# A change to a kernel

A Trainium2 kernel in raw Bass. Each change is traced through the code before it is run; then its result is given, and at the end why.

## The inputs

From the reference program:

~~~python
D_MODEL = 2048
BATCH = 1
SEQ = 256
DEPTH = 1
N_HEADS_ATTN = 8
HEAD_DIM = 128
N_IDX_HEADS = 16
IDX_DIM = 64
TOPK_MAX = 256
Q_BLOCK = 128
N_RET_HEADS = 8
RET_QK_DIM = 128
RET_V_DIM = 256
RET_CHUNK = 128
N_MEM = 256
N_MEM_HEADS = 4
MEM_HEAD_DIM = 256
D_FF = -(-8 * D_MODEL // (3 * 256)) * 256
ROPE_THETA = 10000.0
EPS = 1e-6
N_BRANCHES = 3
A_WIDTH = N_HEADS_ATTN * HEAD_DIM
IDX_Q_WIDTH = N_IDX_HEADS * IDX_DIM
RET_QK_WIDTH = N_RET_HEADS * RET_QK_DIM
RET_V_WIDTH = N_RET_HEADS * RET_V_DIM
MEM_WIDTH = N_MEM_HEADS * MEM_HEAD_DIM
COL_SIZES = (A_WIDTH, A_WIDTH, A_WIDTH, IDX_Q_WIDTH, IDX_DIM, N_IDX_HEADS,
             RET_QK_WIDTH, RET_QK_WIDTH, RET_V_WIDTH, RET_V_WIDTH, MEM_WIDTH, N_BRANCHES * D_MODEL)
COL_SPLITS = tuple(sum(COL_SIZES[:i + 1]) for i in range(len(COL_SIZES) - 1))
IN_COLS = sum(COL_SIZES)
DEPTH_2 = 2
N_A = DEPTH_2 // 2
N_B = DEPTH_2 - N_A
SSM_WIDTH = D_MODEL
SSM_GROUP = 16
SSM_GROUPS = SSM_WIDTH // SSM_GROUP
N_KV = 4
def setup_inputs(seed=0):
    out = dict(first_inputs(seed))
    for name, value in second_inputs(seed + 1).items():
        if name != "x":
            out[name + "_2"] = value
    return out
def setup_inputs(seed=0):
    import zlib
    import numpy as np
    out = dict(_drawn_inputs(seed))
    spreads = {}
    factors = {'g_mem': 6.442,
     'norm_g_2': 8.0,
     'mod_b_2': 8.0,
     'ssm_lam_re_2': 64.0,
     'ssm_lam_im_2': 3.712,
     'ssm_log_step_2': 4.01,
     'ssm_b_re_2': 5.117,
     'ssm_b_im_2': 4.981,
     'ssm_c_re_2': 5.218,
     'ssm_c_im_2': 5.082,
     'ssm_w_glu_2': 3.71,
     'ssm_b_glu_2': 8.0,
     'kv_norm_g_2': 8.0,
     'kv_mod_b_2': 8.0,
     'cmp_pe_2': 8.0,
     'cmp_w1_2': 2.725,
     'cmp_b1_2': 34.723,
     'cmp_b2_2': 64.0,
     'final_norm_g_2': 8.162}
    for name, (base, spread) in spreads.items():
        noise = np.random.default_rng([zlib.crc32(name.encode()), seed]).standard_normal(out[name].shape)
        drawn = base * np.exp(spread * noise) if base else spread * noise
        out[name] = __import__('jax').numpy.asarray(drawn.astype(out[name].dtype))
    for name, factor in factors.items():
        out[name] = (out[name] * factor).astype(out[name].dtype)
    return out
~~~

## The kernel

This version passes the check below. Parts that the changes do not touch are left out, as marked.

~~~python
from contextlib import ExitStack
import concourse.bass as bass
import numpy as np
from concourse import mybir
F32 = mybir.dt.float32
F32R = mybir.dt.float32r
I32 = mybir.dt.int32
ALU = mybir.AluOpType
ACT = mybir.ActivationFunctionType
AX = mybir.AxisListType.X
P = 128
S = 256
D = 2048
TT = S // P
# ... lines 15 to 36 left out
MOD_RUNS = [(("mq", "ik", "iq", "rq", "rk", "rv", "aq", "ak"), (0, 1)), (("mix",), (3, 4)), (("ff0", "fo0"), (5, 6)), (("ff1",), (2,)),
# ... lines 38 to 40 left out
PHASES = [
    ("mk", 8, 4), ("mv", 8, 4), ("mq", 8, 8), ("ik", 1, 2), ("iq", 8, 8), ("rq", 8, 8), ("rk", 8, 8), ("rv", 16, 8),
    ("aq", 8, 8), ("ak", 8, 8), ("av", 8, 4), ("rg", 16, 8), ("mix", 80, 48), ("wo", 16, 8),
    ("ff0", 2 * FF_PARTS[0], FF_PARTS[0]), ("fo0", FF_PARTS[0], 8), ("ff1", 2 * FF_PARTS[1], FF_PARTS[1]),
# ... lines 45 to 90 left out
FFN_FROM, FFN_TO = POS[("unit", "ff0", 0)], POS[("unit", "ff1", 2 * FF_PARTS[1] - 1)] + 1
# ... lines 92 to 105 left out
SSM_CHUNKS, PAIRS = D // P, 4
SSM_B, SSM_C = PAIRS * 2 * P, 2 * P
# ... lines 108 to 111 left out
SSM_RAW_DMAS = PAIRS + 2
# ... lines 113 to 118 left out
S5_PAIRS = SSM_CHUNKS * PAIRS
# ... lines 120 to 234 left out
FFN = [between(spread("ff0"), FF0), between(spread("fo0"), {1: turns_of(FF_GROUPS[0] - 1)}),
       between(spread("ff1"), FF1), between(spread("fo1"), {1: turns_of(sum(FF_GROUPS) - 1)})]
# ... lines 237 to 288 left out
def program(nc, A, out, x_kept):
    with ExitStack() as ctx:
# ... lines 291 to 364 left out
        back_q = [area(80 + 4 * k, 1024).rearrange("p (q a c) -> p q a c", q=PAIRS, a=2) for k in range(2)]
        cos_t = [area(88 + 6 * b, 1024).rearrange("p (q a c) -> p q a c", q=PAIRS, a=2) for b in range(2)]
        sin_t = [area(92 + 6 * b, 512).rearrange("p (q c) -> p q c", q=PAIRS) for b in range(2)]
# ... lines 368 to 370 left out
        fall = area(108, 512).rearrange("p (q c) -> p q c", q=PAIRS)
        rot = [work[:, 2 * k:2 * k + 2, :].rearrange("p a (q c) -> p q a c", q=PAIRS) for k in range(2)]
# ... lines 373 to 375 left out
        raw_w = [ssm_raw[:, 512 + 256 * b:768 + 256 * b].rearrange("p (k q c) -> p k q c", k=2, q=PAIRS) for b in range(2)]
        raw_tmp = [ssm_raw[:, 1024 + 256 * k:1280 + 256 * k] for k in range(2)]
        ssm_kept = nc.dram_tensor("ssm_kept", (SSM_CHUNKS, P, 1024), F32, kind="Internal").ap()
        a_wide = nc.dram_tensor("a_wide", (SSM_CHUNKS, P, 256), F32, kind="Internal").ap()
        frac_kept = nc.dram_tensor("frac_kept", (SSM_CHUNKS, P, 512), F32, kind="Internal").ap()
        turns_t, near_t = (work[:, 5 + k, :].rearrange("p (q c) -> p q c", q=PAIRS) for k in range(2))
        frac_t, whole_t = (early[:, 512 * k:512 * k + 512].rearrange("p (q c) -> p q c", q=PAIRS) for k in range(2))
# ... lines 383 to 388 left out
        def kept(cc):
            return kept_later[cc % 3] if cc else kept_first
        def ssm_b(cc, s):
            return kept(cc)[:, 256 - 256 * s:512 - 256 * s].rearrange("p (a n) -> p a n", a=2)
        def ssm_w(cc):
            return kept(cc)[:, 512:1024].rearrange("p (k q c) -> p k q c", k=4, q=PAIRS)
        def kept_landed(cc):
            return ssm_landed[cc % 3], 16 * (cc // 3 + 1)
# ... lines 397 to 455 left out
        ssm_landed = [sem(f"ssm_in{b}_landed") for b in range(3)]
        ssm_prepared, ssm_u_ready = (sem("ssm_" + n) for n in ("prep", "u"))
        a_kept, raw_landed, raw_kept = sem("ssm_a_kept"), sem("ssm_raw_landed"), sem("ssm_raw_kept")
        direct_cleared, ssm_skipped = sem("ssm_direct_cleared"), sem("ssm_skipped")
        fracs_kept, ssm_frac, ssm_trig, ssm_fall = (sem("ssm_" + n) for n in ("fracs_kept", "frac_landed", "trig", "fall"))
        ssm_in_done, ssm_prod, ssm_back, ssm_direct, ssm_y = (
# ... lines 462 to 466 left out
        consts_made, res_squares = sem("consts_made"), sem("res_squares")
# ... lines 468 to 486 left out
        def multiplied(phase, u):
            return units_done, 2 * POS[("unit", phase, u)] + 2
# ... lines 489 to 500 left out
        def ffn_place(phase, u):
            c = u // 8
            group = c + (phase == "ff1") * FF_GROUPS[0]
# ... lines 504 to 525 left out
        def _(sp):
# ... lines 527 to 534 left out
            def stored(g, h):
                kind, name, u = PLAN[g] if g < UNITS else (None, None, None)
                if kind != "unit" or name not in ("ff0", "ff1"):
# ... lines 538 to 567 left out
        def _(pe):
# ... lines 569 to 653 left out
            def n_unit(phase, u, x, kg, groups, b, i=None, per=0, uses=0):
# ... lines 655 to 657 left out
                for h in range(2):
                    slot = cut_half(phase, u, h, i, per)
                    for kk in range(h * KG // 2, (h + 1) * KG // 2):
                        for w in operand[phase](kg * KG + kk) if u == kg and phase in operand else []:
                            pe.wait_ge(*w)
                        for t in range(TT):
                            for n, (part, w) in enumerate(((0, hi), (0, ring), (1, hi))):
                                cols = w[:, slot, kk * CHUNK:(kk + 1) * CHUNK]
                                if phase in ("ff0", "ff1"):
# ... lines 667 to 695 left out
            N_LHS = {"mv": memT, "av": hT, "rv": hT, "rg": hT, "wo": mixT, "ff0": h2T, "ff1": h2T, "fo0": actT, "fo1": actT, "so": zT,
# ... lines 697 to 721 left out
            def plain_unit(phase, u):
# ... lines 723 to 731 left out
                elif phase in ("ff0", "ff1"):
# ... lines 733 to 761 left out
            def side(step):
# ... lines 763 to 893 left out
                elif kind == "turn_act":
                    part = step[1] // 2 >= FF_GROUPS[0]
                    _, b, made = ffn_place(("ff0", "ff1")[part], 8 * (step[1] // 2 - part * FF_GROUPS[0]))
# ... lines 897 to 986 left out
            def prepare(cc):
# ... lines 988 to 991 left out
                mm.then_inc(ssm_prepared, 1)
            def inputs(cc):
# ... lines 994 to 1000 left out
                for part in range(2):
                    for s, b in enumerate((ssm_b(cc, 0), ssm_b(cc, 1))):
                        for q in range(PAIRS):
# ... lines 1004 to 1007 left out
            def direct_terms(cc):
                bank = free_bank(y_bank(cc - 1))
                pe.wait_ge(*emptied(prep_bank(cc)))
                for m in range(2):
                    for q in range(PAIRS):
# ... lines 1013 to 1016 left out
            def outputs(cc):
                bank = free_bank(y_bank(cc))
                pe.wait_ge(ssm_back, cc + 1)
                for k in range(2):
                    for q in range(PAIRS):
# ... lines 1022 to 1025 left out
                for k in range(2):
                    for q in range(PAIRS):
                        mm = pe.matmul(bank[32 * q:32 * q + 32, 1:HS], ssm_w(cc)[:, 2 + k, q, :],
                                       back_q[0][:, q, k, 0:HS - 1], start=False, stop=(k == 1))
                mm.then_inc(ssm_y, 1)
# ... lines 1031 to 1036 left out
            for cc in range(SSM_CHUNKS):
                if cc + 1 < SSM_CHUNKS:
                    t_unit("su", cc + 1, h3T, own_bank=su_bank(cc + 1))
                if cc + 2 < SSM_CHUNKS:
                    prepare(cc + 2)
                t_unit("sz", cc, h3T, own_bank=sz_bank(cc))
                if cc + 1 < SSM_CHUNKS:
# ... lines 1044 to 1050 left out
        def _(act):
# ... lines 1052 to 1100 left out
            def local(step):
# ... lines 1102 to 1131 left out
                elif step[0] == "few_cut":
                    w, m, top_part, _ = few_w[step[1]]
                    act.wait_ge(late_landed, 16)
                    act.wait_ge(*multiplied("kvn", 7))
# ... lines 1136 to 1172 left out
            def square(phase, c, t):
                n = (phase == "fo1") * 4 * TT + TT * c + t
                if n:
                    act.wait_ge(res_squares, n)
                at = 32 + 4 * t + c
                act.activation(work[:, TMP[0], :], y[:, t, c * CHUNK:(c + 1) * CHUNK], ACT.Square,
                               accum_out=stat[:, at:at + 1]).then_inc(res_squares, 1)
            def wo_square(c, t):
                b = B0["wo"] + 2 * c + t
                if c or t:
                    act.wait_ge(res_squares, TT * c + t)
                act.activation(work[:, TMP[0], :], stream_bank(b), ACT.Square,
                               accum_out=stat[:, 32 + 4 * t + c:33 + 4 * t + c]).then_inc(res_squares, 1)
            def last_of_wo(t):
                act.wait_ge(*((first_tile_done, ENDS["wo"]) if t == 0 else multiplied("wo", 15)))
# ... lines 1188 to 1191 left out
            def keep_gate(n):
                piece = PIECES.index(("s5_gate", "nsa_gate")[n])
                act.wait_ge(*read(SIDE[("mod_turn", piece)]))
                act.dma_start(x_kept[n, :].rearrange("(k p) -> p k", p=P), modv[:, piece, :],
                              allow_slow_non_contiguous=True).then_inc(gate_kept, 16)
# ... lines 1197 to 1199 left out
            def wide_copy(phase, pair, dst):
                act.wait_ge(*multiplied(phase, 2 * pair + 1))
# ... lines 1202 to 1215 left out
            def unit(phase, u):
# ... lines 1217 to 1229 left out
                elif phase in T_DST and u % 2:
                    act.wait_ge(*multiplied(phase, u))
                    copy_bank(phase, u // 2, both(T_DST[phase], u // 2), ACT.Silu if phase == "sz" else ACT.Copy)
                elif phase == "ik":
                    act.wait_ge(*multiplied(phase, u))
# ... lines 1235 to 1240 left out
                elif phase in N_DST and u % 4 == 3:
                    act.wait_ge(*multiplied(phase, u))
# ... lines 1243 to 1249 left out
                elif phase == "rg" and u % 4 == 3:
                    act.wait_ge(*multiplied(phase, u))
# ... lines 1252 to 1256 left out
                elif phase == "wo" and u % 4 == 3 and u < 15:
                    c = u // 4
                    act.wait_ge(*multiplied(phase, u))
                    for t in range(TT):
                        wo_square(c, t)
                elif phase == "mix" and u % MIX_HALF + 1 in MIX_GATES:
                    m = 6 * (u // MIX_HALF) + MIX_GATES.index(u % MIX_HALF + 1)
                    b = B0["mix"] + 4 * m
                    act.wait_ge(*multiplied(phase, u))
# ... lines 1266 to 1269 left out
                elif phase in ("ff0", "ff1") and u % 8 == 3:
                    group, b, made = ffn_place(phase, u)
                    act.wait_ge(*multiplied(phase, u))
# ... lines 1273 to 1278 left out
                elif phase == "fo0" and (u + 1) % (FF_PARTS[0] // KG) == 0:
                    act.wait_ge(*multiplied(phase, u))
# ... lines 1281 to 1288 left out
                elif phase == "glu" and u % 2:
                    act.wait_ge(*multiplied(phase, u))
# ... lines 1291 to 1295 left out
                elif phase == "kvt" and u % 2 and u >= 8:
                    act.wait_ge(*multiplied(phase, u))
                    copy_bank(phase, u // 2, both(ksT if u < 12 else kwT, (u // 2) % 2))
                elif phase == "kvn" and u % 4 == 3:
                    act.wait_ge(*multiplied(phase, u))
# ... lines 1301 to 1306 left out
                elif phase == "nz" and u % 4 == 3:
                    c = u // 4
                    if c == 6:
                        keep_gate(1)
                    act.wait_ge(*multiplied(phase, u))
# ... lines 1312 to 1366 left out
                    if a >= 2:
                        act.wait_ge(*written(SIDE[VALUES[a - 2]]))
                    width = {"cmp_turn": 2 * P, "mem_turn": 2 * S}.get(kind, LOW)
                    act.activation(work[:, probT[a % 2], 0:width], side_bank(n)[:, 0:width], ACT.Copy).then_inc(done, 1)
                elif kind == "turn_act":
                    act.wait_ge(*written(n))
                    act.activation(r32(act_tiles(actT[0], step[1])), side_bank(n), ACT.Copy).then_inc(rounded, 1)
                elif kind in ("mem_values", "att_values", "turn_y", "turn_mix", "turn_o"):
                    j = step[1]
                    act.wait_ge(*written(n))
                    dst = {"mem_values": o_cT, "att_values": o_aT, "turn_y": o_bT, "turn_mix": mixT, "turn_o": oT}[kind][0]
                    if kind == "att_values":
                        act.activation(r32(dst[:, j, :]), side_bank(n)[:, 0:S], ACT.Copy).then_inc(rounded, 1)
                    else:
                        act.activation(r32(both(dst, j)), side_bank(n), ACT.Copy).then_inc(rounded, 1)
                    if kind == "mem_values" and j == N_MEM - 1:
                        act.dma_start(decay, A["decay"].rearrange("p (h t) -> p h t", h=N_RET)).then_inc(decay_landed, 16)
                elif kind == "ret_values" and step[1] == N_RET - 1:
                    act.wait_ge(ret_var, 1)
                    act.activation(stat[:, 48:64], stat[:, 48:64], ACT.Sqrt).then_inc(ret_root, 1)
                elif kind == "mem_row":
                    act.wait_ge(*written(n))
                    act.activation(mem_factor_row, side_bank(n)[:, 0:S], ACT.Copy).then_inc(done, 1)
                elif kind == "mod_sum":
                    act.wait_ge(*written(n))
                    act.activation(sums_of(step[1])[:, 0:CHUNK], side_bank(n), ACT.Copy).then_inc(done, 1)
                elif kind == "s5_rows":
                    act.wait_ge(*written(n))
                    act.activation(aT, side_bank(n)[0:64, 0:2 * P], ACT.Copy).then_inc(done, 1)
                    act.wait_ge(*read(n))
                    act.dma_start(a_wide.rearrange("c (q r) n -> (c q) r n", r=32),
                                  aT.unsqueeze(1).broadcast_to([64, 32, 2 * P])).then_inc(a_kept, 16)
                elif kind == "cmp_hidden":
                    act.wait_ge(*written(n))
                    act.activation(hid[:, step[1], :], side_bank(n)[:, 0:NKV * N_CMP], ACT.Gelu_apprx_tanh).then_inc(done, 1)
                elif kind == "cmp_out" and step[1] == 0:
                    act.wait_ge(*written(n))
                    act.activation(kcT, side_bank(n)[:, 0:NKV * N_CMP], ACT.Identity, bias=b2_col).then_inc(done, 1)
                elif kind == "ngate":
                    act.wait_ge(*written(n))
                    act.activation(few[kind][0:3 * NQ, :], side_bank(n)[0:3 * NQ, 0:S], ACT.Copy).then_inc(done, 1)
                elif kind == "ngate_back":
                    act.wait_ge(*written(n))
                    act.activation(gates.rearrange("p t n -> p (t n)"), side_bank(n)[:, 0:TT * 3 * NQ],
                                   ACT.Sigmoid).then_inc(done, 1)
            def steps(todo):
                for step in todo:
                    for x in visited(step):
                        cut(POS[x] + LEAD)
                    if step[0] == "unit":
                        unit(step[1], step[2])
                    elif step[0] in LOCAL:
                        if step[0] != "mod":
                            local(step)
                    else:
                        side(step)
            def branch_root(n, t):
                act.wait_ge(res_mean, TT * n + t + 1)
                act.activation(stat[:, 40 + t:41 + t], stat[:, 40 + t:41 + t], ACT.Sqrt).then_inc(res_root, 1)
            act.wait_ge(consts_made, CONSTS_MADE)
            act.wait_ge(consts_landed, 32)
            act.activation(c_act[:, :], vecs[:, V["c"], :], ACT.Silu).then_inc(act_ready, 1)
            load_root_table()
            cut(0, halves_=(0,))
            steps(MIXER[:KT // 4])
            act.dma_start(x_in, A["x"].rearrange("(t p) n -> p t n", p=P)).then_inc(x_landed, 16)
            act.dma_start(pos_i, A["positions"].broadcast_to([P, S])).then_inc(pos_landed, 16)
            act.dma_start(s5_raw, A["s5_raw"]).then_inc(s5_raw_landed, 16)
            cut(0, halves_=(1,))
            steps(MIXER[KT // 4:KT // 2])
            cut(1)
            act.wait_ge(tables_landed, 32)
            steps(MIXER[KT // 2:])
            steps(MIX)
            act.wait_ge(*written(SIDE[("mod_turn", MIX_PIECE + 1)]))
            act.dma_start(xr, A["x"].rearrange("(t p) n -> p t n", p=P)).then_inc(x_again_landed, 16)
            act.dma_start(row, A["g_post_mix"].broadcast_to([P, D])).then_inc(rows_landed, 16)
            act.wait_ge(raw_kept, 16 * SSM_CHUNKS)
            steps(OUT)
            first_branch()
# ... lines 1447 to 1454 stand in the diff
                bank = stream_bank(prep_bank(cc))
# ... lines 1456 to 1473 stand in the diff
                col = s5[:, S_MAG2, PAIRS * cc:PAIRS * cc + PAIRS].unsqueeze(2).broadcast_to([P, PAIRS, HS - 1])
                act.activation(fall[:, :, 1:HS], col, ACT.Copy).then_inc(ssm_fall, 1)
            def inputs_turned(cc):
                last = cc == SSM_CHUNKS - 1
                b = su_bank(cc)
                act.wait_ge(*multiplied("su", cc))
                if cc >= 2:
                    act.wait_ge(*emptied(y_bank(cc - 2)))
                act.activation(ssm_u[cc % 2], by_parity(stream_bank(b)[:, 0:S]), ACT.Copy).then_inc(ssm_u_ready, 1)
                act.wait_ge(ssm_u_ready, cc + 1)
                act.nop().then_inc(evacuated[b % 4], 2 if last else 1)
            def direct_block(cc):
                act.wait_ge(ssm_direct, cc + 1)
                act.wait_ge(*((ssm_skipped, cc) if cc else (direct_cleared, 1)))
                small = stream_bank(y_bank(cc - 1))[:, 256:288]
                for q in range(PAIRS):
                    rows = slice(32 * q, 32 * q + 32)
                    ins = act.activation(direct[rows, rows], small[rows, :], ACT.Copy)
                    if q < PAIRS - 1:
                        did(ins)
                ins.then_inc(evacuated[y_bank(cc - 1) % 4], 1)
            def gelus(first, end):
# ... lines 1496 to 1525 stand in the diff
                    inputs_turned(cc + 1)
# ... lines 1527 to 1534 stand in the diff
                if cc + 1 < SSM_CHUNKS:
                    falls(cc + 1)
                if cc in GELU_AT and cc < SSM_CHUNKS - 1:
                    gelus(*GELU_AT[cc])
            act.wait_ge(ssm_y, SSM_CHUNKS)
            act.wait_ge(ssm_gelu, len(GELU_AT) - 1)
            for q in range(4):
                if q == 3:
                    gelus(*GELU_AT[SSM_CHUNKS - 1])
                    act.wait_ge(ssm_gelu, len(GELU_AT))
                act.activation(r32(yT[0][:, 4 * q:4 * q + 4, :]), uT[:, 4 * q:4 * q + 4, :], ACT.Copy).then_inc(y_hi, 1)
            load_gate(0)
            steps(S5_GLU + S5_OUT)
            act.dma_start(early[:, 0:LATE], A["late"]).then_inc(late_landed, 16)
            steps(NSA)
            load_gate(1)
            act.dma_start(final_row, A["final_norm_g"].broadcast_to([P, D])).then_inc(final_row_landed, 16)
            steps(NSA_OUT)
        @block.vector
        def _(dve):
            did = Steps(dve, dve_steps)
            def then(ins):
                did(ins)
                did.wait()
            def rms_scale(tag, t):
                n_norm, parts = NORMS[tag], NORM_PARTS[tag]
                by_tile = parts if tag in ("x1", "x2") else 1
                dve.wait_ge(norm_squares, SQUARES[tag] - (TT - 1 - t) * by_tile)
                then(dve.tensor_reduce(stat[:, t:t + 1], stat[:, 32 + 4 * t:32 + 4 * t + parts], AX, ALU.add))
                dve.tensor_scalar(stat[:, 2 + t:3 + t], stat[:, t:t + 1], 1.0 / D, EPS, ALU.mult, ALU.add).then_inc(norm_mean, 1)
                dve.wait_ge(norm_root, TT * n_norm + t + 1)
                then(dve.reciprocal(stat[:, 4 + t:5 + t], stat[:, 2 + t:3 + t]))
            def rms(tag, src, dst, t):
                rms_scale(tag, t)
                for c in range(D // CHUNK):
                    cols = slice(c * CHUNK, (c + 1) * CHUNK)
                    dve.tensor_scalar(dst[:, t, cols], src[:, t, cols], stat[:, 4 + t:5 + t], None,
                                      ALU.mult).then_inc(norm_scaled, 1)
            def angles():
                dve.wait_ge(pos_landed, 16)
                then(dve.tensor_copy(rope_pos, pos_i))
                for w in range(2):
                    r, k = rope_ang[w], rope_k
                    then(dve.tensor_scalar(r, rope_pos, freq[:, w:w + 1], None, ALU.mult))
                    then(dve.tensor_scalar(k, r, 1.0 / TURN, ROUND, ALU.mult, ALU.add))
                    then(dve.tensor_scalar(k, k, -ROUND, None, ALU.add))
                    then(dve.scalar_tensor_tensor(out=r, in0=k, scalar=-TURN_HI, in1=r, op0=ALU.mult, op1=ALU.add))
                    then(dve.scalar_tensor_tensor(out=r, in0=k, scalar=-TURN_LO, in1=r, op0=ALU.mult, op1=ALU.add))
                    dve.tensor_scalar(r, r, -PI, PI, ALU.max, ALU.min).then_inc(ang_ready, 1)
                    dve.wait_ge(ang_ready, w + 1)
            def s5_states():
                lr, li, dt, w_, e_, a_, b_, c_ = (s5_raw[:, 0, :], s5_raw[:, 1, :], s5_dt, s5_tmp[0], s5_tmp[1], s5_tmp[2],
                                                 s5_tmp[3], s5_tmp[4])
                mag, turn, a_re, a_im, f_im = (s5[:, r, :] for r in range(5))
                f_re = modv[:, MIX_PIECE:MIX_PIECE + 4, :].rearrange("p a k -> p (a k)")
                yield
                dve.wait_ge(s5_raw_landed, 16)
                dve.wait_ge(s5_ready, 1)
                then(dve.tensor_tensor(w_, lr, dt, ALU.mult))
                then(dve.tensor_scalar(w_, w_, -20.0, 1.0 / 32, ALU.max, ALU.mult))
                then(dve.tensor_scalar(e_, w_, 1.0 / 8, 1.0, ALU.mult, ALU.add))
                for m in range(7, 1, -1):
                    then(dve.tensor_tensor(e_, e_, w_, ALU.mult))
                    then(dve.tensor_scalar(e_, e_, 1.0 / m, 1.0, ALU.mult, ALU.add))
                yield
                then(dve.tensor_tensor(e_, e_, w_, ALU.mult))
                for _ in range(5):
                    then(dve.scalar_tensor_tensor(out=e_, in0=e_, scalar=2.0, in1=e_, op0=ALU.add, op1=ALU.mult))
                then(dve.tensor_scalar(mag, e_, 1.0, None, ALU.add))
                yield
                then(dve.tensor_tensor(a_, li, dt, ALU.mult))
                then(dve.tensor_scalar(b_, a_, 1.0 / TURN, ROUND, ALU.mult, ALU.add))
                then(dve.tensor_scalar(b_, b_, -ROUND, None, ALU.add))
                then(dve.scalar_tensor_tensor(out=a_, in0=b_, scalar=-TURN_HI, in1=a_, op0=ALU.mult, op1=ALU.add))
                then(dve.scalar_tensor_tensor(out=a_, in0=b_, scalar=-TURN_LO, in1=a_, op0=ALU.mult, op1=ALU.add))
                then(dve.tensor_scalar(turn, a_, 1.0 / TURN, None, ALU.mult))
                dve.tensor_scalar(s5_thr, a_, -PI, PI, ALU.max, ALU.min).then_inc(s5_ready, 1)
                yield
                dve.wait_ge(trig_done, 1)
                then(dve.tensor_tensor(a_, s5_sin, mag, ALU.mult))
# ... lines 1615 to 1938 left out
            def unit(phase, u):
                if phase == "mk" and u % 2 and u > 1:
                    dve.wait_ge(*multiplied(phase, u))
# ... lines 1942 to 1972 left out
                elif phase == "fo1" and (u + 1) % (FF_PARTS[1] // KG) == 0 and u + 1 < FF_PARTS[1]:
                    dve.wait_ge(*multiplied(phase, u))
# ... lines 1975 to 1979 left out
                elif phase == "mix" and u % MIX_HALF + 1 in MIX_ENDS:
# ... lines 1981 to 1983 left out
                    dve.wait_ge(*multiplied(phase, u))
# ... lines 1985 to 1995 left out
                elif phase in ("ff0", "ff1") and u % 8 == 7:
                    _, b, made = ffn_place(phase, u)
                    dve.wait_ge(*multiplied(phase, u))
# ... lines 1999 to 2003 left out
                elif phase == "wo" and u % 4 == 3 and u < 15:
                    dve.wait_ge(*multiplied(phase, u))
# ... lines 2006 to 2068 left out
            def times_gain(n, c, t):
                cols = slice(c * CHUNK, (c + 1) * CHUNK)
                dve.wait_ge(rows_landed, 16 * (n + 1))
                dve.wait_ge(res_squares, TT * (4 * n + c) + t + 1)
# ... lines 2073 to 2082 left out
            def add_branch(n, t):
                dve.wait_ge(res_squares, TT * (4 * n + 3) + t + 1)
# ... lines 2085 to 2098 left out
            def add_gated(phase, c, t):
# ... lines 2100 to 2102 left out
                dve.wait_ge(*((first_tile_done, ENDS[phase]) if (c, t) == (3, 0) else multiplied(phase, 4 * c + 3)))
# ... lines 2104 to 2126 left out
            for t in range(TT):
                dve.wait_ge(*((first_tile_done, ENDS["wo"]) if t == 0 else multiplied("wo", 15)))
# ... lines 2129 to 2137 left out
            for t in range(TT):
                dve.wait_ge(*((first_tile_done, ENDS["fo1"]) if t == 0 else multiplied("fo1", FF_PARTS[1] - 1)))
# ... lines 2140 to 2143 left out
            def products(cc):
                dve.wait_ge(ssm_in_done, cc + 1)
                dve.wait_ge(ssm_trig, cc + 1)
# ... lines 2147 to 2150 left out
                dve.tensor_tensor(rot[1], drive, sin_t[cc % 2].unsqueeze(2).broadcast_to([P, PAIRS, 2, HS]),
                                  ALU.mult).then_inc(ssm_prod, 1)
            def skip(cc):
                b = y_bank(cc)
                dve.wait_ge(ssm_y, cc + 1)
# ... lines 2156 to 2169 left out
            def back(cc):
                did(dve.tensor_tensor(back_q[0], rot[0], cos_t[cc % 2], ALU.mult))
                did(dve.tensor_tensor(back_q[1], rot[0], sin_t[cc % 2].unsqueeze(2).broadcast_to([P, PAIRS, 2, HS]),
# ... lines 2173 to 2185 left out
            for cc in range(SSM_CHUNKS):
                later = cc + 1 < SSM_CHUNKS
# ... lines 2188 to 2195 left out
                scan(cc)
                if later:
                    cut(POS[("unit", "su", cc + 1)] + LEAD, halves_=(1,))
                did.wait()
                back(cc)
                cut(POS[("unit", "sz", cc)] + LEAD, halves_=(0,))
                did.wait()
                back_sums().then_inc(ssm_back, 1)
                cut(POS[("unit", "sz", cc)] + LEAD, halves_=(1,))
            skip(SSM_CHUNKS - 1).then_inc(evacuated[y_bank(SSM_CHUNKS - 1) % 4], 1)
            for q in range(4):
                dve.wait_ge(y_hi, q + 1)
                dve.tensor_tensor(r32(yT[1][:, 4 * q:4 * q + 4, :]), uT[:, 4 * q:4 * q + 4, :], as32(yT[0][:, 4 * q:4 * q + 4, :]),
                                  ALU.subtract).then_inc(y_cut, 1)
            steps(S5_GLU + S5_OUT)
            for t in range(TT):
                add_gated("so", 3, t)
                rms("x3", xr, xn, t)
            steps(NSA)
            steps(NSA_OUT)
            for t in range(TT):
                add_gated("no", 3, t)
                rms_scale("out", t)
                for half in range(2):
                    z = y_out[:, t, half * (D // 2):(half + 1) * (D // 2)]
                    dve.tensor_scalar(z, z, stat[:, 4 + t:5 + t], None, ALU.mult).then_inc(out_ready, 1)
        @block.gpsimd
        def _(pool):
            did = Steps(pool, pool_steps)
            pool.memset(ones[:, :], 1.0).then_inc(consts_made, 1)
            pool.memset(half_pi[:, :], float(np.pi / 2)).then_inc(consts_made, 1)
            pool.memset(round_up[:, :], ROUND).then_inc(consts_made, 1)
            pool.memset(minus_half_pi[:, :], -float(np.pi / 2)).then_inc(consts_made, 1)
            did(pool.memset(turn_sign, 1.0))
            did.wait()
            for which, start, end in ((0, 0, 64), (1, 0, 32), (1, 64, 96)):
                did(pool.memset(turn_sign[start:end, which:which + 1], -1.0))
                did.wait()
            pool.nop().then_inc(consts_made, 1)
            pool.wait_ge(s5_params, 1)
            pool.wait_ge(a_kept, 16)
            pool.wait_ge(ret_gated, TT * 4)
            for cc in range(SSM_CHUNKS):
                if cc:
                    pool.wait_ge(raw_kept, 16 * cc)
                for q in range(PAIRS):
                    rows, cols = slice(32 * q, 32 * q + 32), slice(256 * q, 256 * q + 256)
                    pool.dma_start(ssm_raw[rows, 0:256], A["ssm_bc"][cc, rows, cols]).then_inc(raw_landed, 16)
                pool.dma_start(ssm_raw[:, 512:768], a_wide[cc]).then_inc(raw_landed, 16)
                pool.dma_start(ssm_raw[:, 768:1024], A["ssm_bc"][cc, :, SSM_B:SSM_COLS]).then_inc(raw_landed, 16)
                pool.wait_ge(raw_landed, 16 * SSM_RAW_DMAS * (cc + 1))
                ab = [x.rearrange("p (a n) -> p a n", a=2) for x in raw_tmp]
                for k in range(2):
                    did(pool.tensor_tensor(ab[k], raw_b, raw_a[:, k, :].unsqueeze(1).broadcast_to([P, 2, P]), ALU.mult))
                did.wait()
                did(pool.tensor_tensor(raw_ab[:, 0, :], ab[0][:, 0, :], ab[1][:, 1, :], ALU.subtract))
                did(pool.tensor_tensor(raw_ab[:, 1, :], ab[0][:, 1, :], ab[1][:, 0, :], ALU.add))
                for b in range(2):
                    did.wait()
                    w = [x.rearrange("p (k q c) -> p k q c", k=2, q=PAIRS) for x in raw_tmp]
                    factors = s5_f[:, 2 * b:2 * b + 2, PAIRS * cc:PAIRS * (cc + 1)].unsqueeze(3).broadcast_to([P, 2, PAIRS, 32])
                    for part in range(2):
                        c = raw_c[:, part, :].rearrange("p (q c) -> p q c", q=PAIRS)
                        did(pool.tensor_tensor(w[part], c.unsqueeze(1).broadcast_to([P, 2, PAIRS, 32]), factors, ALU.mult))
                    did.wait()
                    did(pool.tensor_tensor(raw_w[b][:, 0], w[0][:, 0], w[1][:, 1], ALU.subtract))
                    did(pool.tensor_tensor(raw_w[b][:, 1], w[0][:, 1], w[1][:, 0], ALU.add))
                did.wait()
                pool.dma_start(ssm_kept[cc], ssm_raw[:, 0:1024]).then_inc(raw_kept, 16)
            pool.wait_ge(res_added, RES_ADDED["x1"])
            for cc in range(SSM_CHUNKS):
                col = s5[:, S_TURN, PAIRS * cc:PAIRS * cc + PAIRS].unsqueeze(2).broadcast_to([P, PAIRS, HS])
                did(pool.tensor_tensor(turns_t, even_times.unsqueeze(1).broadcast_to([P, PAIRS, HS]), col, ALU.mult))
                if cc:
                    pool.wait_ge(fracs_kept, 16 * cc)
                did.wait()
                did(pool.tensor_scalar(near_t, turns_t, ROUND, None, ALU.add))
                did.wait()
                did(pool.tensor_scalar(near_t, near_t, -ROUND, None, ALU.add))
                did.wait()
# ... lines 2276 to 2283 stand in the diff
    k, n = w.shape
    return w.reshape(k // P, P, n // P, P).transpose(2, 1, 0, 3).reshape(n // P, P, -1)
def n_units(w):
    k, n = w.shape
    return w.reshape(k // (KG * P), KG, P, n // CHUNK, CHUNK).transpose(3, 0, 2, 1, 4).reshape(-1, P, UNIT)
def kernel(**inputs):
    import concourse.bacc as bacc
    from concourse.bass_utils import run_bass_kernel_spmd
    x = {n: np.asarray(a) for n, a in inputs.items()}
    f = np.float32
    w = x["w_in"][0]
    cols, at = {}, 0
    for name, n in (("aq", 1024), ("ak", 1024), ("av", 1024), ("iq", 1024), ("ik", 64), ("iw", 16), ("rq", 1024),
                    ("rk", 1024), ("rv", 2048), ("rg", 2048), ("mq", 1024), ("ga", D), ("gb", D), ("gc", D)):
        cols[name] = w[:, at:at + n]
        at += n
    mem_kv, kv = x["w_mem_kv"][0], x["w_kv_2"]
    qg = x["nsa_w_qg_2"][0]
    s_in = x["ssm_w_in_2"][0]
    ff = x["w_ffn_in"][0]
    mix = [n_units(cols["ga"]).reshape(4, 4, P, UNIT), n_units(x["w_branch_a"][0]).reshape(4, 2, P, UNIT),
           n_units(cols["gb"]).reshape(4, 4, P, UNIT), n_units(x["w_branch_b"][0]).reshape(4, 4, P, UNIT),
           n_units(cols["gc"]).reshape(4, 4, P, UNIT), n_units(x["w_branch_c"][0]).reshape(4, 2, P, UNIT)]
    gate_up = np.stack([t_units(ff[:, :FF_T * P]), t_units(ff[:, FF_T * P:])], 1).reshape(2 * FF_T, P, UNIT)
    kv_cols = kv.reshape(D, 6, NKV * HD)
    cw = x["cmp_w1_2"].reshape(2, 2, CMP_STRIDE, HD, HD).transpose(0, 1, 3, 2, 4).reshape(4, P, UNIT)
    z = qg[:, NQ * HD + 3 * NQ:].reshape(D, 3, NKV, HPG * HD).transpose(0, 2, 1, 3).reshape(D, 3 * NQ * HD)
    mod_w, kvm = x["mod_w_2"], x["kv_mod_w_2"]
    m = [a.reshape(KT, P, D) for a in (mod_w[0][:, D:2 * D], mod_w[0][:, :D], mod_w[0][:, 2 * D:], kvm[:, :D], kvm[:, D:],
                                       mod_w[1][:, :D], mod_w[1][:, D:2 * D], mod_w[1][:, 2 * D:])]
    fo = x["w_ffn_out"][0]
    split = FF_PARTS[0]
    phases = {
        "mk": t_units(mem_kv[:, :1024]), "mv": n_units(mem_kv[:, 1024:]), "mq": t_units(cols["mq"]),
        "ik": t_units(np.concatenate([cols["ik"], cols["ik"]], 1)), "iq": t_units(cols["iq"]), "aq": t_units(cols["aq"]),
        "av": n_units(cols["av"]), "ak": t_units(cols["ak"]), "rq": t_units(cols["rq"]), "rk": t_units(cols["rk"]),
        "rv": n_units(cols["rv"]), "rg": n_units(cols["rg"]), "mix": np.concatenate(mix, 1).reshape(-1, P, UNIT),
        "wo": n_units(x["w_out"][0]), "ff0": gate_up[:2 * split], "ff1": gate_up[2 * split:],
        "fo0": n_units(fo[:split * P]), "fo1": n_units(fo[split * P:]),
        "su": t_units(s_in[:, :D]), "sz": t_units(s_in[:, D:]), "glu": t_units(x["ssm_w_glu_2"][0]),
        "so": n_units(x["ssm_w_out_2"][0]), "kvt": t_units(kv_cols[:, [0, 1, 2, 4]].reshape(D, -1)), "cw": cw,
        "kvn": n_units(kv_cols[:, [3, 5]].reshape(D, -1)), "nq": t_units(qg[:, :NQ * HD]), "nz": n_units(z),
        "no": n_units(x["nsa_w_o_2"][0]),
    }
    stream = np.zeros((STREAM_UNITS, P, UNIT), f)
    for g, (kind, name, u) in enumerate(ORDER):
        stream[g] = phases[name][u] if kind == "unit" else m[name][u]
    mod_b, kvb = x["mod_b_2"], x["kv_mod_b_2"]
    biases = [mod_b[0][D:2 * D], mod_b[0][:D], mod_b[0][2 * D:], kvb[:D], kvb[D:], mod_b[1][:D], mod_b[1][D:2 * D],
              mod_b[1][2 * D:]]
    def on_partitions(v):
        return v.reshape(-1, P).T
    vec_rows = [x["g_pre_mix"][0], x["g_mem"][0], x["g_pre_ffn"][0], x["norm_g_2"][0], x["norm_g_2"][1],
                x["kv_norm_g_2"], x["c_2"][0], x["ssm_b_glu_2"][0], x["ssm_d_2"][0], *biases]
    pos = np.arange(S)
    tok = pos.reshape(TT, P).T
    causal = np.where(pos[None, None] <= tok[:, :, None], 0.0, NEG).astype(f)
    perms = np.zeros((P, 2, P), f)
    freq = np.zeros((P, 2), f)
    for k, d in enumerate((HD, 64)):
        for m in range(P):
            head, r = divmod(m, d)
            perms[head * d + (r + d // 2) % d, k, m] = -1.0 if r < d // 2 else 1.0
        fr = np.power(f(10000.0), (-np.arange(0, d, 2, dtype=f) / f(d)).astype(f)).astype(f)
        freq[:, k] = np.tile(np.concatenate([fr, fr]), P // d)
    log_gamma = np.log1p(-np.exp2(-5.0 - np.arange(N_RET)))
    gap = pos[None, :] - np.arange(P)[:, None]
    decay = np.where(gap[:, None] >= 0, np.exp(np.maximum(gap, 0)[:, None] * log_gamma[None, :, None]), 0.0) * HD ** -0.5
    ends = np.arange(N_CMP) * CMP_STRIDE + CMP_LEN - 1
    keep = (ends[None, None] <= tok[:, :, None])
    cst = np.concatenate([np.eye(P, dtype=f), causal.reshape(P, -1), np.broadcast_to(pos.astype(f), (P, S)),
                          np.concatenate([on_partitions(v) for v in vec_rows], 1), freq], 1)
    w_iw = cols["iw"].reshape(KT, P, N_IDX).transpose(1, 0, 2).reshape(P, -1)
    w_ng = qg[:, NQ * HD:NQ * HD + 3 * NQ].reshape(KT, P, 3 * NQ).transpose(1, 0, 2).reshape(P, -1)
    b1 = np.zeros((P, 2, HD), f)
    b1[0] = x["cmp_b1_2"]
    late = np.concatenate([
        w_ng, x["cmp_w2_2"].transpose(1, 0, 2).reshape(P, -1), b1.reshape(P, -1),
        np.broadcast_to(x["cmp_b2_2"][1], (P, HD)), x["cmp_pe_2"].transpose(2, 0, 1).reshape(P, -1),
        np.where(keep, 0.0, NEG).reshape(P, -1), keep.reshape(P, -1).astype(f), x["cmp_b2_2"][0][:, None]], 1)
# ... lines 2364 to 2367 left out
    bc = np.zeros((SSM_CHUNKS + 1, P, SSM_COLS), f)
    bmat = bc[:SSM_CHUNKS, :, :SSM_B].reshape(SSM_CHUNKS, PAIRS, 2, 16, PAIRS, 2, 2, 64)
    cmat = np.zeros((SSM_CHUNKS, 2, 64, 2, PAIRS, 2, 16), f)
    for part, name in enumerate(("ssm_b_re_2", "ssm_b_im_2")):
        b = x[name][0].reshape(SSM_CHUNKS, PAIRS, 2, 64, 16)
        for q in range(PAIRS):
            for g in range(2):
                bmat[:, q, g, :, q, part, g, :] = b[:, q, g].transpose(0, 2, 1)
    bc[:SSM_CHUNKS, :, :SSM_B] = bmat.reshape(SSM_CHUNKS, P, SSM_B)
    for part, name in enumerate(("ssm_c_re_2", "ssm_c_im_2")):
        c = x[name][0].reshape(SSM_CHUNKS, PAIRS, 2, 16, 64)
        for g in range(2):
            cmat[:, g, :, part, :, g, :] = c[:, :, g].transpose(0, 3, 1, 2)
    bc[:SSM_CHUNKS, :, SSM_B:] = cmat.reshape(SSM_CHUNKS, P, SSM_C)
# ... lines 2382 to 2395 left out
~~~

## The check

Each version is built for the chip and then run in the instruction-level simulator with its race detector on. The run must end, and the outputs must be finite and agree with the reference within bounds. A version can fail by a data race, a semaphore race, a deadlock, NaN or inf, wrong values, a read of memory that it has not written, or a refusal by the build. The simulator fills memory that was never written with NaN and refuses most reads of bytes that still belong to an earlier tile. The race detector takes semaphore waits and drains, with what follows from them, as order. Queue order serves between TensorE's matmuls and transposes, except in the row-tile case below; on another engine it does not order a compute instruction's write after an earlier compute instruction's read, whatever the distance. It also counts as data races, when nothing orders them, two engines on one PSUM bank and 32-partition quadrant, reads included; two matmuls from different row tiles of one tiling mode into one bank and quadrant; and two Pool instructions in which different Q7 cores both read or both write the same 16 partitions, the cores being counted from each operand's start partition. A wait on an engine's compute instruction covers its earlier compute instructions. Most reads of SBUF or PSUM bytes last written under another tensor's name are refused, padding included.

## Change 1, to the kernel above

~~~diff
--- before.py
+++ after.py
@@ -1447,8 +1447,6 @@
             steps(BEFORE_FFN)
             for part in FFN[:3]:
                 steps(part)
-            def load(cc):
-                act.dma_start(kept(cc), ssm_kept[cc]).then_inc(ssm_landed[cc % 3], 16)
             def prepared(cc):
                 last = cc == SSM_CHUNKS - 1
                 act.wait_ge(ssm_prepared, cc + 1)
@@ -1456,18 +1454,18 @@
                 did(act.activation(b_turned[cc % 2][:, 0, :], bank[:, 256:384], ACT.Copy))
                 act.activation(b_turned[cc % 2][:, 1, :], bank[:, 384:512], ACT.Copy,
                                scale=-1.0).then_inc(evacuated[prep_bank(cc) % 4], 2 if last else 1)
-            def load_fracs(cc):
-                if cc:
-                    act.wait_ge(ssm_trig, cc)
-                act.dma_start(whole_t, frac_kept[cc].rearrange("p (q c) -> p q c", q=PAIRS)).then_inc(ssm_frac, 16)
-            def tables(cc):
+            def sines(cc):
                 act.wait_ge(ssm_frac, 16 * (cc + 1))
                 did(act.activation(frac_t, whole_t, ACT.Abs))
                 did(act.activation(sin_t[cc % 2], whole_t, ACT.Sin, scale=TURN_F))
                 did.wait()
+            def cosines(cc):
                 did(act.activation(cos_t[cc % 2][:, :, 0, :], frac_t, ACT.Sin, scale=-TURN_F, bias=half_pi[:, 0:1]))
                 act.activation(cos_t[cc % 2][:, :, 1, :], frac_t, ACT.Sin, scale=TURN_F,
                                bias=minus_half_pi[:, 0:1]).then_inc(ssm_trig, 1)
+            def tables(cc):
+                sines(cc)
+                cosines(cc)
             def falls(cc):
                 if cc:
                     act.wait_ge(ssm_back, cc)
@@ -1496,30 +1494,20 @@
                 act.wait_ge(*emptied(y_bank(end - 1)))
                 part = uT[:, first:end, :].rearrange("p c t -> p (c t)")
                 act.activation(part, part, ACT.Gelu_apprx_tanh).then_inc(ssm_gelu, 1)
-            act.wait_ge(fracs_kept, 16 * SSM_CHUNKS)
-            load(0)
             steps(FFN[3])
             branch_and_sum(1, "x2", last_of_fo1)
-            load_fracs(0)
-            load(1)
-            act.wait_ge(res_squares, 2 * 4 * TT)
-            load(2)
-            keep_gate(0)
             steps(BEFORE_S5)
             prepared(0)
-            tables(0)
+            sines(0)
+            inputs_turned(0)
+            cosines(0)
+            prepared(1)
             cut(POS[("unit", "su", 0)] + LEAD)
-            inputs_turned(0)
-            prepared(1)
-            load(3)
-            load_fracs(1)
+            keep_gate(0)
             falls(0)
             for cc in range(SSM_CHUNKS):
                 if cc + 1 < SSM_CHUNKS:
                     cut(POS[("unit", "su", cc + 1)] + LEAD)
-                    if cc >= 2 and cc + 2 < SSM_CHUNKS:
-                        act.wait_ge(ssm_y, cc)
-                        load(cc + 2)
                 direct_block(cc)
                 if cc + 1 < SSM_CHUNKS:
                     tables(cc + 1)
@@ -1527,8 +1515,6 @@
                 if cc + 2 < SSM_CHUNKS:
                     prepared(cc + 2)
                 cut(POS[("unit", "sz", cc)] + LEAD)
-                if cc + 2 < SSM_CHUNKS:
-                    load_fracs(cc + 2)
                 act.wait_ge(*multiplied("sz", cc))
                 act.activation(zT[1][:, cc, :], stream_bank(sz_bank(cc))[:, 0:S],
                                ACT.Silu).then_inc(evacuated[sz_bank(cc) % 4], 2 if cc == SSM_CHUNKS - 1 else 1)
@@ -2276,8 +2262,27 @@
                 did(pool.tensor_tensor(near_t, near_t, turns_t, ALU.subtract))
                 did.wait()
                 pool.dma_start(frac_kept[cc].rearrange("p (q c) -> p q c", q=PAIRS), near_t).then_inc(fracs_kept, 16)
+            def load(cc):
+                pool.dma_start(kept(cc), ssm_kept[cc]).then_inc(ssm_landed[cc % 3], 16)
+            def load_fracs(cc):
+                pool.dma_start(whole_t, frac_kept[cc].rearrange("p (q c) -> p q c", q=PAIRS)).then_inc(ssm_frac, 16)
+            pool.wait_ge(fracs_kept, 16 * SSM_CHUNKS)
+            pool.wait_ge(*multiplied("ff1", 0))
+            load(0)
             pool.wait_ge(res_added, RES_ADDED["x2"])
+            load_fracs(0)
+            load(1)
             pool.memset(direct, 0.0).then_inc(direct_cleared, 1)
+            pool.wait_ge(res_squares, 2 * 4 * TT)
+            load(2)
+            pool.wait_ge(ssm_prepared, 1)
+            load(3)
+            for cc in range(1, SSM_CHUNKS):
+                pool.wait_ge(ssm_trig, cc)
+                load_fracs(cc)
+                if cc >= 2 and cc + 2 < SSM_CHUNKS:
+                    pool.wait_ge(ssm_y, cc)
+                    load(cc + 2)
             pool.wait_ge(*written(SIDE[("cmp_hidden", 1)]))
             pool.memset(v_blocks, 0.0).then_inc(v_zero, 1)
 def t_units(w):
~~~

### Trace

1. Hunks in order.
 - `load(cc)` leaves ACT (`kept(cc)`, `ssm_landed[cc % 3]`).
 - `load_fracs` leaves ACT; `tables` splits into `sines` (`frac_t`, `sin_t`) and `cosines` (`cos_t`, `ssm_trig`).
 - The prologue loses `act.wait_ge(fracs_kept, 16 * SSM_CHUNKS)`, all loads and ACT's `res_squares` 16 wait. `inputs_turned(0)` moves before `cosines(0)`, the `su` 0 `cut` after `prepared(1)`, and `keep_gate(0)` after that.
 - The ACT loop loses the `ssm_y` wait with its load, and `load_fracs(cc + 2)`.
 - Pool gains both helpers, the waits and a loop over cc = 1..15.

2. Does the DRAM data exist before Pool reads it? `frac_kept` has 16 stores of +16, and Pool waits `fracs_kept` for 256, their full sum. For `ssm_kept`, Pool's raw loop waits only `16 * cc`, hence 240 before the last store. ACT waits `raw_kept` 256 before `steps(OUT)`. The wo squares follow on ACT, DVE waits for `res_squares` before adding the branch, and Pool then waits `res_added` for x1. The last store is therefore ordered before `load(0)`.

3. Can the `ssm_landed` counts mix?
 - Semaphore 0 takes loads 0, 3, 6, 9, 12, 15. Load 3 is issued after `ssm_prepared` 1, which PE raises once `prepare(0)` is done with chunk 0's B data.
 - Semaphore 1 takes loads 1, 4, and so on; load 4 comes at cc = 2, after `ssm_y` 2, meaning `outputs(1)` is complete.
 - Semaphore 2: load 5 comes at cc = 3 after `ssm_y` 3, so `outputs(2)` is complete.
 - Last trip: cc = 13 waits `ssm_y` 13 and issues load 15 over `kept(12)`, whose last reader is `outputs(12)`, the thirteenth increment.

 The Trainium skill's DMA page warns that two DMAs in flight on one semaphore can fill each other's count. Here each predecessor on a given semaphore has been consumed before its successor is issued.

4. Is `whole_t` overwritten while being read? `load_fracs(1)` waits `ssm_trig` 1. That increment sits on the second cosine, after `did.wait()` on the Abs and the Sin. The cosines read `frac_t`, not `whole_t`. For cc = 8, `ssm_trig` 8 follows chunk 7's sines, and cc = 15 needs 15. `ssm_frac` reaches 16, then 32, up to 256, and ACT passes each value before the next load can be issued. The write-after-read and the count are both closed.

5. Is there a cycle through the Pool loop? At cc = 1, `load_fracs(1)` needs `cosines(0)`, in the ACT prologue. At cc = 2 Pool needs `ssm_trig` 2, from `tables(1)` in ACT trip 0, then `ssm_y` 2 before load 4. PE asks for load 4 at `prepare(4)` in trip 2, after `outputs(0)` and `outputs(1)`. ACT asks for fracs 3 at `tables(3)` in trip 2. Pool issues those after load 4, which needs only `outputs(1)`. The old ACT trip 2 held the same `ssm_y` 2 wait. At cc = 13 the values are 13 and 13, both from earlier trips; cc = 14 and 15 issue no chunk load. No circular dependency appears.

6. Does the prologue order hang? `inputs_turned(0)` waits for `multiplied("su", 0)`. That needs unit `su` 0 cut, whereas the delayed `cut(POS[("unit", "su", 0)] + LEAD)` concerns the unit LEAD places later. `su` 1 is multiplied in PE's loop, after the prologue that must supply `prepare(1)`. `prepared(1)` waits `ssm_prepared` 2; `inputs_turned(0)` has already raised `ssm_u_ready`. Evacuation order remains `prepared(0)`, `inputs_turned(0)`, `prepared(1)`. DVE's `products(0)` needs `ssm_trig` 1, which now comes after `su` 0. PE's printed `su` path does not require products. Lines 1031 to 1036 are left out, but nothing shown turns this into a cycle.

7. Is `cosines(0)` safe after the interposed `inputs_turned(0)`? `frac_t` is complete through `did.wait()` in `sines(0)`. `inputs_turned` writes `ssm_u[0]` and makes no `did` step, so the Steps count is intact.

8. What did the removed ACT wait on `fracs_kept` protect? Pool's fraction loop writes `turns_t` and `near_t`, which are `work[:, 5]` and `work[:, 6]`, and its DMA reads `near_t`. ACT's fo1 `square` writes `work[:, TMP[0], :]`. With `TMP[0]` at 5 or 6, nothing printed would now order the fo1 squares after the fraction stores. TMP is left out. The wait's other clear purpose was the DRAM reads by ACT's `load_fracs`, and that purpose moved to Pool with the loads. The danger stays open, but no printed line shows an overlap.

9. Are the destinations free at the new times? `load(0)` used to follow all ff1 steps on ACT; it now follows `multiplied("ff1", 0)`, which covers PE's ff0 and fo0 work. The base of `kept_first` is left out. `load_fracs(0)` and `load(1)` follow the full `res_added` count for x2 instead of ACT's `branch_and_sum`. `load(2)` keeps its `res_squares` 16 wait, which equals 2 * 4 * 2. `load(3)` now needs one prepare instead of two; PE completion covers its earlier reads. These guards fit distinct last users, but the aliases cannot be checked from the printed lines.

10. Is `keep_gate(0)` late? It reads `modv` and raises `gate_kept`; it still precedes `load_gate(0)` on ACT, and its own wait on `read(...)` remains. No printed writer touches that gate piece in between.

11. Are the operands legal? Pool issues plain F32 DRAM to SBUF copies, with no cast or transpose, on the SWDGE path that the Trainium skill's DMA page gives for GpSimd. PSUM is not touched. `direct` is still cleared after x2 and before `direct_block(0)` through `direct_cleared`; the interposed DMAs do not wait for it.

12. Weighing: the semaphore arithmetic and buffer recycling close on every trip. The riskiest visible new access is the reload of `kept((cc + 2))`, closed by `pool.wait_ge(ssm_y, cc)`. What remains is aliasing: `work` slots 5 and 6 against TMP after the removed wait, and the earlier `load(0)`. Either would be a data race, but neither is established. The forecast is a pass, with a race as the main alternative.

Verdict before the run: it passes the check (chance of passing: 66 in 100).

### Result

The version passed the check.

## Why change 1 passed

A near version failed with a semaphore race:

~~~text
SemaphoreRace: Pool (I-30050) increments semaphore 158:ssm_in0_landed from 16 to 32 and is not ordered after PE (I-11551)'s wait for it >= 16, which can be met by Pool (I-30043) (incremented it to 16) and also by this update: on hardware the wait may pass after either.
~~~

From that version to this one:

~~~diff
--- before.py
+++ after.py
@@ -2276,4 +2276,5 @@
             pool.wait_ge(res_squares, 2 * 4 * TT)
             load(2)
+            pool.wait_ge(ssm_prepared, 1)
             load(3)
             for cc in range(1, SSM_CHUNKS):
~~~

`load(3)` is the riskiest spot. `load(cc)` increments `ssm_landed[cc % 3]`, so chunks 0 and 3 share `ssm_in0_landed`, and `kept_landed(0)` asks for 16. Their destinations differ: `kept_first` for chunk 0 and a `kept_later` buffer for chunk 3. The hazard is therefore the count, not the bytes.

The near version lacked `pool.wait_ge(ssm_prepared, 1)`. Its message names Pool's increment from 16 to 32, unordered after PE's wait for 16. That increment is `load(3)`, the 16 came from `load(0)`, and PE's wait is likely the one ahead of `prepare(0)`'s matmuls.

With the line in place, `prepare(0)` ends in `mm.then_inc(ssm_prepared, 1)`. Value 1 shows that PE has passed its wait, so the second increment follows it. In the kernel before the change, `load(3)` followed `prepared(1)` on ACT, which waited for `ssm_prepared` 2.

The deciding rule lies behind the message: an increment that could also meet a wait, and that the wait did not count, must be ordered after that wait or after the increments that the wait counted. The Trainium skill's DMA page gives the chip's reason: parts of two DMAs in flight can together fill one count. The near version's harm on hardware is not run. Later reloads are held back by `pool.wait_ge(ssm_y, cc)`.

The trace in hindsight. The forecast was right. Step 3 decided it: it tied `load(3)` on semaphore 0 to `ssm_prepared` 1 and checked the later reloads up to load 15, issued at cc = 13 over `kept(12)` after `ssm_y` 13. Step 12 put the main weight on the `ssm_y` wait, while the near run shows that `load(3)` needs an order as well, which the `ssm_prepared` wait gives.



Steps 6, 8 and 9 rested partly on left-out lines: the rest of PE's prologue, `TMP`, and the bases of the kept buffers. The pass settles in the simulator that no deadlock and no detected race arises from them. It does not say whether `TMP[0]` avoids `work` slots 5 and 6 or another order protects them, and it settles nothing about the chip.

To carry over. When DMA loads move to another queue, check for each reused landing semaphore that the next increment is ordered after the consumer's wait on the previous one, or after the increments that this wait counts, even when the two loads write different buffers.
